# A change to a kernel

A Trainium2 kernel in Tile. Each change is traced through the code before it is run; then its result is given, and at the end why.

## The inputs

From the reference program:

~~~python
D_MODEL = 2048
BATCH = 1
SEQ = 512
DEPTH = 2
DEC_BATCH = 8
DEC_SEQ = 4
PAST_LEN = 2048
PAGE_SIZE = 128
N_ATTN_LAYERS = (DEPTH + 1) // 2
N_SSM_LAYERS = DEPTH // 2
N_HEADS = 16
N_KV_HEADS = 4
HEAD_DIM = 128
ATTN_WIDTH = N_HEADS * HEAD_DIM
KV_GROUP = N_HEADS // N_KV_HEADS
N_IDX_HEADS = 16
IDX_DIM = 64
TOPK_MAX = 256
Q_BLOCK = 128
ATTN_SPLITS = (ATTN_WIDTH, N_KV_HEADS * HEAD_DIM, N_KV_HEADS * HEAD_DIM, ATTN_WIDTH,
               N_IDX_HEADS * IDX_DIM, IDX_DIM, N_IDX_HEADS)
ATTN_IN_COLS = sum(ATTN_SPLITS)
NUM_BUCKETS = 32
MAX_EXACT = NUM_BUCKETS // 2
MAX_DISTANCE = 128
SSM_WIDTH = D_MODEL
SSM_GROUP = 16
SSM_GROUPS = SSM_WIDTH // SSM_GROUP
SSM_STATE = 64
SSM_BLOCK = 128
DT_MIN = 0.001
DT_MAX = 0.1
PLE_DIM = 256
RMS_EPS = 1e-6
kernel_name = "dsa_s5_hybrid_decode_step"
F32 = jnp.float32
~~~

The reference program's inputs, by name, type and shape:

~~~text
x_prompt: float32 [1, 512, 2048]
x_sample: float32 [8, 4, 2048]
cache_k: float32 [1, 160, 128, 4, 128]
cache_v: float32 [1, 160, 128, 4, 128]
cache_kidx: float32 [1, 160, 128, 64]
state_ssm_re: float32 [1, 8, 128, 64]
state_ssm_im: float32 [1, 8, 128, 64]
page_table: int32 [8, 16]
p_prompt: float32 [2, 1, 512, 256]
p_sample: float32 [2, 8, 4, 256]
norm_w: float32 [2, 2048]
final_norm_w: float32 [2048]
rel_bias: float32 [32, 16]
attn_w_in: float32 [1, 2048, 6224]
attn_w_out: float32 [1, 2048, 2048]
ssm_w_in: float32 [1, 2048, 4096]
ssm_lambda_re: float32 [1, 128, 64]
ssm_lambda_im: float32 [1, 128, 64]
ssm_log_dt: float32 [1, 128]
ssm_b_re: float32 [1, 128, 64, 16]
ssm_b_im: float32 [1, 128, 64, 16]
ssm_c_re: float32 [1, 128, 16, 64]
ssm_c_im: float32 [1, 128, 16, 64]
ssm_d: float32 [1, 2048]
ssm_w_glu: float32 [1, 2048, 2048]
ssm_b_glu: float32 [1, 2048]
ssm_w_out: float32 [1, 2048, 2048]
ple_norm_w: float32 [2, 2048]
ple_w_gate: float32 [2, 2048, 2048]
ple_w_proj: float32 [2, 256, 2048]
~~~

## The kernel

This version passes the check below. Parts that the changes do not touch are left out, as marked.

~~~python
import math
from contextlib import ExitStack, nullcontext
import numpy as np
import concourse.bass as bass
import concourse.tile as tile
from concourse import mybir
from concourse.bass import IndirectOffsetOnAxis, ds
from concourse._compat import with_exitstack
F32 = mybir.dt.float32
F32R = mybir.dt.float32r
BF16 = mybir.dt.bfloat16
I32 = mybir.dt.int32
AF = mybir.ActivationFunctionType
ALU = mybir.AluOpType
AX = mybir.AxisListType
PSUM = bass.MemoryType.PSUM
P = 128
D = 2048
KB = 16
SEQ = 512
NB = 8
TS = 4
T = 544
HT = 272
PAST = 2048
NPOOL = 160
NPG = 16
TOPK_P = 128
TOPK_S = 256
EPS = 1e-6
BIG = 1e30
INADM = -3.0e38
MARK = -3.4e38
QSC = 128 ** -0.5
LS = PAST + 32
def _lay_cols(a):
    k, n = a.shape
    return np.ascontiguousarray(a.reshape(k // P, P, n // P, P).transpose(2, 1, 0, 3))
def _perm1():
    order = []
    for kr in range(8):
        k = 7 - kr
        if k < 4:
            order += [SEQ + 4 * b + k for b in range(NB)]
        order += [8 * c + k for c in range(64)]
    return np.array(order)
# ... lines 47 to 86 left out
def lay_inputs(i):
# ... lines 88 to 92 left out
    out["x"] = x.T.reshape(KB, P, T)
    pp = np.stack([cat(f("p_prompt")[l], f("p_sample")[l], 256) for l in range(2)])
    pp[1] = pp[1][perm]
    out["p"] = pp.transpose(0, 2, 1).reshape(2, 2, P, T)
    out["ck"] = f("cache_k")[0].transpose(0, 3, 2, 1).reshape(NPOOL * P, 512)
    out["cv"] = f("cache_v")[0].reshape(NPOOL * P, 512)
    out["cki"] = f("cache_kidx")[0].transpose(0, 2, 1).reshape(NPOOL * 64, P)
    out["pt"] = f("page_table").reshape(1, NB * NPG)
    cols = lambda a: a.reshape(-1, KB, P).transpose(2, 1, 0)
    out["nw"] = np.concatenate([cols(f("norm_w")), cols(f("ple_norm_w")), cols(f("final_norm_w")),
                                cols(f("ssm_b_glu"))], axis=2)
    out["rb"] = f("rel_bias")
    w = f("attn_w_in")[0]
    out["wq"] = _lay_cols(w[:, :2048])
    out["wk"] = _lay_cols(w[:, 2048:2560])
    out["wv"] = _lay_cols(w[:, 2560:3072])
    out["wg"] = _lay_cols(w[:, 3072:5120])
    out["wqi"] = _lay_cols(w[:, 5120:6144])
    out["wki"] = w[:, 6144:6224].reshape(KB, P, 80).transpose(1, 0, 2)
    out["wo"] = _lay_cols(f("attn_w_out")[0])
    ws = f("ssm_w_in")[0]
    wu = ws[:, :2048].reshape(D, KB, 8, 16).transpose(0, 1, 3, 2).reshape(D, 2048)
    out["wu"] = _lay_cols(wu)
    out["wg1"] = _lay_cols(ws[:, 2048:])
    out["wglu"] = _lay_cols(f("ssm_w_glu")[0])
    out["wo1"] = _lay_cols(f("ssm_w_out")[0])
    out["wpg"] = np.stack([_lay_cols(f("ple_w_gate")[l]) for l in range(2)])
    out["wpp"] = f("ple_w_proj").reshape(2, 2, P, 4, 512).transpose(0, 3, 2, 1, 4)
    gpn = lambda a: a.reshape(64, 2, 64).transpose(1, 2, 0).reshape(P, 64)
    dupn = lambda a: np.concatenate([a.T, a.T], axis=0)
    both = lambda a: np.concatenate([gpn(a), dupn(a)], axis=1)
    ldt = np.broadcast_to(f("ssm_log_dt")[0][:, None], (P, 64))
    out["lam"] = np.stack([both(f("ssm_lambda_re")[0]), both(f("ssm_lambda_im")[0]), both(ldt)], axis=1)
    b_re, b_im = f("ssm_b_re")[0], f("ssm_b_im")[0]
    b1 = lambda a: a.reshape(64, 2, 64, 16).transpose(1, 2, 0, 3).reshape(P, 64, 16)
    out["b1"] = np.stack([b1(b_re), b1(b_im)], axis=1)
    bn = lambda a: a.transpose(1, 0, 2)
    out["b2"] = np.stack([np.concatenate([bn(b_re), bn(b_im)]), np.concatenate([bn(b_im), bn(b_re)])], axis=1)
    c_re, c_im = f("ssm_c_re")[0], f("ssm_c_im")[0]
    cn = lambda a: a.transpose(2, 0, 1)
    out["c2"] = np.stack([np.concatenate([cn(c_re), cn(c_im)]), np.concatenate([cn(c_im), cn(c_re)])], axis=1)
    dd = f("ssm_d")[0].reshape(32, 4, 16)
    d2 = np.zeros((4, 32, 32), np.float32)
    d2[:, :16, :] = dd.transpose(1, 2, 0)
    out["sd"] = d2.reshape(P, 32)
    h0 = lambda a: a[0].reshape(NB, 64, 2, 64).transpose(2, 3, 1, 0).reshape(P, 64, NB)
    out["h0"] = np.stack([h0(f("state_ssm_re")), h0(f("state_ssm_im"))], axis=1)
    out["c_a"], out["c_b"] = _consts()
    return {k: np.ascontiguousarray(v) for k, v in out.items()}
OUT_SHAPES = [(KB, P, T), (4, P, T), (4, P, T), (64, T), (2, P, 64), (2, P, 64, NB)]
def unlay_outputs(o):
    y, k, v, ki, sp, ss = o
    inv = np.empty(T, np.int64)
    inv[_perm1()] = np.arange(T)
    y = np.ascontiguousarray(y.reshape(D, T).T[inv])
    kv = lambda a: np.ascontiguousarray(a.transpose(2, 0, 1))
    k, v, ki = kv(k), kv(v), np.ascontiguousarray(ki.T)
    g = lambda a: np.ascontiguousarray(a.reshape(2, 64, 64).transpose(2, 0, 1).reshape(1, 1, P, 64))
    gs = lambda a: np.ascontiguousarray(a.reshape(2, 64, 64, NB).transpose(3, 2, 0, 1).reshape(1, NB, P, 64))
    return (y[:SEQ].reshape(1, SEQ, D), y[SEQ:].reshape(NB, TS, D),
            k[:SEQ].reshape(1, 1, SEQ, 4, P), v[:SEQ].reshape(1, 1, SEQ, 4, P), ki[:SEQ].reshape(1, 1, SEQ, 64),
            g(sp[0]), g(sp[1]),
            k[SEQ:].reshape(1, NB, TS, 4, P), v[SEQ:].reshape(1, NB, TS, 4, P), ki[SEQ:].reshape(1, NB, TS, 64),
            gs(ss[0]), gs(ss[1]))
@with_exitstack
def trunk(ctx: ExitStack, tc: tile.TileContext, a: dict, outs: list, upto: int = 99, dbg: dict = None):
    nc = tc.nc
    pe, act, dve, pool, sp = nc.tensor, nc.scalar, nc.vector, nc.gpsimd, nc.sync
    o_y, o_k, o_v, o_ki, o_sp, o_ss = outs
    dbg = dbg or {}
    def opn(st, name, bufs=1, side="left"):
        return st.enter_context(tc.tile_pool(name=name, bufs=bufs, side=side, reuse_waits="tile"))
    const = opn(ctx, "const")
    wp = opn(ctx, "wp", 3)
    xpool, tpool = [None], [None]
    plin = ctx.enter_context(tc.tile_pool(name="plin", bufs=2, space=PSUM))
    pps = ctx.enter_context(tc.tile_pool(name="pps", bufs=4, space=PSUM))
    def bank(name):
        return pps.tile([P, 512], F32, name=name, tag="ps")
    def lin2(name):
        return plin.tile([P, 2, 512], F32, name=name, tag="lin")
    def mm(out, lhsT, rhs, start, stop):
        pe.matmul(out, lhsT=lhsT, rhs=rhs, start=start, stop=stop)
    ca = const.tile([P, CA_N], F32, name="ca")
    sp.dma_start(ca, a["c_a"])
    ident = ca[:, CA_ID:CA_ID + P]
    nw = const.tile([P, KB, 6], F32, name="nw")
    sp.dma_start(nw, a["nw"])
    rstd = const.tile([P, T], F32, name="rstd")
    def halves(t):
        return t.rearrange("p (c n) -> p c n", c=2)
    rstd2 = halves(rstd)
    def new_x(pl=None):
        return ((pl or xpool[0]).tile([P, T], F32R, name="xh", tag="xh"),
                (pl or xpool[0]).tile([P, T], F32R, name="xl", tag="xl"))
    def split(x, src, wcol=None):
        xh, xl = x
        if wcol is None:
            act.activation(xh, src, AF.Copy)
            dve.tensor_tensor(xl, src, xh.bitcast(F32), op=ALU.subtract)
        else:
            act.activation(xh, src, AF.Copy, scale=wcol)
            dve.scalar_tensor_tensor(xl, src, wcol, xh.bitcast(F32), op0=ALU.mult, op1=ALU.subtract)
        return x
    def make_x(src, wcol=None, pl=None):
        return split(new_x(pl), src, wcol)
    lo_eng = [dve]
    def load_w(src, shape):
        n = shape[0] * shape[1]
        raw = wp.tile([P, 1024], F32, name="wraw", tag="wraw", bufs=2)
        hi = wp.tile([P, 1024], F32R, name="whi", tag="whi")
        lo = wp.tile([P, 1024], F32R, name="wlo", tag="wlo")
        sp.dma_start(raw[:, :n].rearrange("p (k m) -> p k m", k=shape[0]), src)
        act.activation(hi[:, :n], raw[:, :n], AF.Copy)
        lo_eng[0].tensor_tensor(lo[:, :n], raw[:, :n], hi[:, :n].bitcast(F32), op=ALU.subtract)
        return (hi[:, :n].rearrange("p (k m) -> p k m", k=shape[0]),
                lo[:, :n].rearrange("p (k m) -> p k m", k=shape[0]))
    def mm3(outs2, wh, wl, x, first, last):
        xh, xl = x
        for n, (w_, x_) in enumerate(((wh, xh), (wh, xl), (wl, xh))):
            for c in range(2):
                mm(outs2[c], w_, x_[:, c * HT:(c + 1) * HT], first and n == 0, last and n == 2)
    def linear(wsrc, X, nblk, evac, M=P, first=None):
        for m in range(nblk):
            ps = lin2("lin")
            for hf in range(2):
                wh, wl = first[hf] if first and m == 0 else load_w(wsrc(m, hf), (8, M))
                for k in range(8):
                    kk = hf * 8 + k
                    mm3([ps[:M, c, :HT] for c in range(2)], wh[:, k, :], wl[:, k, :], X[kk], kk == 0, kk == 15)
            evac(m, ps[:M, :, :HT])
            yield
    def wblk(w):
        return lambda m, hf: w[m][:, hf * 8:(hf + 1) * 8, :]
    def weave(main, side, n, drain=True):
        for i, _ in enumerate(main):
            for _ in range(n(i) if callable(n) else n):
                next(side, None)
        if drain:
            for _ in side:
                pass
    def run(gen):
        for _ in gen:
            pass
    def chain(*gens):
        for g in gens:
            yield from g
    def tmp(name):
        return tpool[0].tile([P, T], F32, name=name, tag="t")
    class Norm:
        def __init__(self, *accs):
            self.accs = accs
            self.seen = set()
        def add(self, src, which=0):
            acc, eng = self.accs[which], (dve, pool)[which]
            if which not in self.seen:
                self.seen.add(which)
                act.activation(acc, src, AF.Square)
            else:
                sq = tmp("sq")
                act.activation(sq, src, AF.Square)
                eng.tensor_tensor(acc, acc, sq, op=ALU.add)
        def rstd(self, out):
            var = self.accs[0]
            t = tmp("nr")
            for c in range(2):
                cc = slice(c * HT, (c + 1) * HT)
                ps = bank("nps")
                for i, acc in enumerate(self.accs):
                    mm(ps[:, :HT], ca[:, CA_ONE:CA_ONE + P], acc[:, cc], i == 0, i == len(self.accs) - 1)
                dve.tensor_scalar(var[:, cc], ps[:, :HT], EPS, None, op0=ALU.add)
                act.activation(out[:, cc], var[:, cc], AF.Sqrt)
                dve.reciprocal(out[:, cc], out[:, cc])
                dve.tensor_tensor(t[:, cc], out[:, cc], out[:, cc], op=ALU.mult)
                dve.tensor_tensor(t[:, cc], t[:, cc], var[:, cc], op=ALU.mult)
                dve.tensor_scalar(t[:, cc], t[:, cc], -0.5, 1.5, op0=ALU.mult, op1=ALU.add)
                dve.tensor_tensor(out[:, cc], out[:, cc], t[:, cc], op=ALU.mult)
            return out
    l0 = ctx.enter_context(ExitStack())
    up = opn(l0, "up", 17)
    def unit(name):
        return up.tile([P, T], F32, name=name, tag="u")
    dsg = tc.dram_tile([KB, P, T], F32, name="dsg")
    dh1 = tc.dram_tile([KB, P, T], F32, name="dh1")
    attn = l0.enter_context(ExitStack())
    ac = opn(attn, "ac")
    xs = ctx.enter_context(ExitStack())
    xpool[0] = opn(xs, "xp", 16, "right")
    st0 = attn.enter_context(ExitStack())
    tpool[0] = opn(st0, "tu", 3)
    ac2 = opn(st0, "ac2")
    nst = st0.enter_context(ExitStack())
    n0p = opn(nst, "n0p")
    wki = lambda m, hf: a["wki"][:, hf * 8:(hf + 1) * 8, :]
    first = [load_w(wki(0, hf), (8, 80)) for hf in range(2)]
    n0 = Norm(*[n0p.tile([P, T], F32, name=f"nacc{i}") for i in range(2)])
    X = []
    for k in range(KB):
        xu = unit("xin")
        (sp if k % 2 else act).dma_start(xu, a["x"][k])
        X.append(make_x(xu, nw[:, k, 0:1]))
        n0.add(xu, int(k % 3 == 2))
    n0.rstd(rstd)
    nst.close()
    negid = ac.tile([P, P], BF16, name="negid")
    dve.tensor_scalar(negid, ident, BIG, None, op0=ALU.mult)
    nsel = [ac.tile([P, 128 * (tt + 1)], BF16, name=f"nsel{tt}") for tt in range(4)]
    expd = ac.tile([P, 4, P], BF16, name="expd")
    nsel_s = ac.tile([P, LS], BF16, name="nsel_s")
    pti = ac.tile([P, NB * NPG], I32, name="pti")
    sp.dma_start(pti, bass.AP(tensor=a["pt"].tensor, offset=a["pt"].offset, ap=[[0, P], [1, NB * NPG]]))
    idk = ac.tile([P, NB * NPG], I32, name="idk")
    dve.tensor_scalar(idk, pti, 128.0, ca[:, CA_ROW:CA_ROW + 1], op0=ALU.mult, op1=ALU.add)
    idi = ac.tile([P, 4, NPG], I32, name="idi")
    for b2 in range(2):
        rows = slice(64 * b2, 64 * b2 + 64)
        dve.tensor_scalar(idi[rows], pti[rows].rearrange("p (r e j) -> p r e j", e=2, j=NPG)[:, :, b2], 64.0,
                          ca[rows, CA_ROW + 1:CA_ROW + 2], op0=ALU.mult, op1=ALU.add)
    dvec = tc.dram_tile([16, P, 384], F32, name="dvec")
    HS = P * 384
    kw = tmp("kw")
    kz = [ac2.tile([P, T], F32, name=f"kz{i}") for i in range(2)]
    cb = ac2.tile([P, CB_OH], F32, name="cb")
    sp.dma_start(cb, a["c_b"][:, :CB_OH])
    def tables():
        cbb = tmp("cbb")
        sp.dma_start(cbb[:, :512], a["c_b"][:, CB_EX:])
        dve.tensor_copy(expd, cbb[:, :512].rearrange("p (a b) -> p a b", a=4))
        cbb = tmp("cbb")
        sp.dma_start(cbb[:, :512], a["c_b"][:, CB_OH:CB_EX])
        dve.tensor_copy(nsel[0], cbb[:, 384:512])
        rb = ac2.tile([32, 16], F32, name="rb")
        sp.dma_start(rb, a["rb"])
        vps = bank("vps")
        mm(vps[:16, :384], rb, cbb[:32, :384], True, True)
        vec = tmp("vec")
        act.copy(vec[:16, :384], vps[:16, :384])
        sp.dma_start(dvec, vec[:16, None, :384].to_broadcast([16, P, 384]))
    pool.memset(kz[0][64:128], 0.0)
    pool.memset(kz[1][0:64], 0.0)
    def evac_ki(m, ps):
        dve.tensor_tensor(halves(kw[:80]), ps, rstd2[:80], op=ALU.mult)
        act.copy(kz[0][0:64], kw[0:64])
        sp.dma_start(kz[1][64:128], kw[0:64])
        sp.dma_start(o_ki, kw[0:64])
    run(linear(wki, X, 1, evac_ki, M=80, first=first))
    tables()
    qi = [unit(f"qi{m}") for m in range(8)]
    def evac_qi(m, ps):
        dve.tensor_tensor(halves(qi[m]), ps, rstd2, op=ALU.mult)
    prm = st0.enter_context(ExitStack())
    pq = opn(prm, "pq")
    ops = []
    W = 192
    cnt = [0]
    def pt_(name=None):
        cnt[0] += 1
        return pq.tile([P, W], F32, name=f"pq{cnt[0]}" if name is None else name)
    def tt(o, x, y, op):
        ops.append(lambda: dve.tensor_tensor(o, x, y, op=op))
        return o
    def tsc(o, x, s1, s2, op0, op1=None):
        if op1 is None:
            ops.append(lambda: dve.tensor_scalar(o, x, s1, None, op0=op0))
        else:
            ops.append(lambda: dve.tensor_scalar(o, x, s1, s2, op0=op0, op1=op1))
        return o
    MAGIC = 12582912.0
    M_, A_, S_ = ALU.mult, ALU.add, ALU.subtract
    ni = pq.tile([P, W], I32, name="ni")
    def horner(o, x, cs):
        tsc(o, x, cs[0], cs[1], M_, A_)
        for c in cs[2:]:
            tt(o, o, x, M_)
            tsc(o, o, c, None, A_)
        return o
    tn, tr, tq = pt_(), pt_(), pt_()
    def expf(o, x):
        tsc(o, x, -87.0, 88.0, ALU.max, ALU.min)
        tsc(tn, o, 1.0 / math.log(2.0), MAGIC, M_, A_)
        tsc(tn, tn, MAGIC, None, S_)
        tsc(tr, tn, -0.693359375, None, M_)
        tt(tr, tr, o, A_)
        tsc(tq, tn, 2.12194440e-4, None, M_)
        tt(tr, tr, tq, A_)
        horner(o, tr, [1.0 / math.factorial(n) for n in range(8, -1, -1)])
        tsc(tn, tn, 127.0, 8388608.0, A_, M_)
        ops.append(lambda: dve.tensor_copy(ni, tn))
        return tt(o, o, ni.bitcast(F32), M_)
    lam = pq.tile([P, 3, W], F32, name="lam")
# ... lines 383 to 402 left out
    for _ in range(2):
# ... lines 404 to 407 left out
    one = pq.tile([P, 2, W], F32, name="one")
    dve.memset(one[:, 0], 1.0)
    dve.memset(one[:, 1], 0.0)
    a1 = pq.tile([P, 2, W], F32, name="a1")
# ... lines 412 to 414 left out
    co = pq.tile([P, 2, W], F32, name="co")
# ... lines 416 to 433 left out
    def powers():
# ... lines 435 to 437 left out
        for n in range(2, 9):
            w = pq.tile([P, 2, W], F32, name="pw", bufs=3)
            dve.tensor_tensor(w[:, 0], p[:, 0], ar, op=M_)
            dve.tensor_tensor(tq, p[:, 1], ai, op=M_)
            dve.tensor_tensor(w[:, 0], w[:, 0], tq, op=S_)
            yield
            dve.tensor_tensor(w[:, 1], p[:, 0], ai, op=M_)
            dve.tensor_tensor(tq, p[:, 1], ar, op=M_)
            dve.tensor_tensor(w[:, 1], w[:, 1], tq, op=A_)
            sp.dma_start(dpw[:, :, n], w)
            if n in (4, 8):
                e3 = pq.tile([P, 3, 64], F32, name="e3")
# ... lines 450 to 452 left out
                sp.dma_start(dpa[n // 4 - 1], e3)
            yield
            p = w
    def param_ops():
        for op in ops:
            op()
            yield
        yield from powers()
    params = param_ops()
    weave(linear(wblk(a["wqi"]), X, 8, evac_qi), params, 24)
    prm.close()
    ks = st0
    vtok = ac.tile([P, 4, 512], F32, name="vtok")
    vnew = ac.tile([32, 512], F32, name="vnew")
    kT = [ac.tile([P, T], F32, name=f"kT{g}") for g in range(4)]
    qpad = ac.tile([P, NB, 4, 32], F32, name="qpad")
# ... lines 469 to 471 left out
    def prompt_scores():
        wtok, sc = [], []
        for tt in range(1, 4):
            wps = bank("wps")
            pe.transpose(wps[:, :80], kw[:80, tt * P:(tt + 1) * P], ident[:80, :80])
            w_ = ip.tile([P, 16], F32, name=f"wtok{tt}")
            act.activation(w_, wps[:, 64:80], AF.Copy, scale=1.0 / 32)
            wtok.append(w_)
        def scores(tt):
            S = P * (tt + 1)
            s = ip2.tile([P, 512], F32, name="sc")[:, :S]
            sc.append(s)
            for h in range(16):
                qps = bank("qps")
                mm(qps[:, :S], qi[h // 2][:, tt * P:(tt + 1) * P], kz[h % 2][:, :S], True, True)
                rl = ip2.tile([P, 512], F32, name="rl")
                act.activation(rl[:, :S], qps[:, :S], AF.Relu)
                wcol = wtok[tt - 1][:, h:h + 1]
                if h == 0:
                    dve.tensor_scalar(s[:, :S - P], rl[:, :S - P], wcol, None, op0=ALU.mult)
                    dve.scalar_tensor_tensor(s[:, S - P:], rl[:, S - P:S], wcol, cb[:, CB_M0:CB_M0 + P],
                                             op0=ALU.mult, op1=ALU.add)
                else:
                    dve.scalar_tensor_tensor(s, rl[:, :S], wcol, s, op0=ALU.mult, op1=ALU.add)
                if h % 2:
                    yield
        def select(tt):
            s = sc[tt - 1]
            for r in range(TOPK_P // 8):
                m8 = ip2.tile([P, 8], F32, name="m8")
                dve.max(m8, s)
                dve.match_replace(s, m8, s, MARK)
                if r % 2:
                    yield
            dve.tensor_scalar(nsel[tt], s, MARK, None, op0=ALU.is_gt)
        yield from chain(scores(1), scores(2), select(1), scores(3))
        yield "rest"
        yield from chain(select(2), select(3))
    def sample_scores():
        qbd = ip.tile([P, 4, P], F32, name="qbd")
        pool.memset(qbd, 0.0)
        qis = ip2.tile([P, 512], F32, name="rl")[:, :256].rearrange("p (m c) -> p m c", m=8)
        for m in range(8):
            pool.tensor_copy(qis[:, m, :], qi[m][:, SEQ:T])
        for h2 in range(2):
            sps = bank("sps")
            mm(sps[:, :256], cb[:, CB_S0 + h2 * P:CB_S0 + (h2 + 1) * P], qis.rearrange("p m c -> p (m c)"), True, True)
            sv = sps[:, :256].rearrange("p (m r e t) -> p r e m t", m=8, r=4, e=2)
            for b2 in range(2):
                rows = slice(64 * b2, 64 * b2 + 64)
                for pr in range(4):
                    act.copy(qbd[rows, pr, 64 * b2:64 * b2 + 64].rearrange("p (m e t) -> p e m t", m=8, e=2)[:, h2],
                             sv[rows, pr, b2])
        yield
        wps = bank("wps")
        mm(wps[:, :32], cb[:80, CB_REP:CB_REP + P], kw[:80, SEQ:T], True, True)
        wbd = ip.tile([P, 4, 32], F32, name="wbd")
        pool.memset(wbd, 0.0)
        dve.scalar_tensor_tensor(wbd[:, :, :8], wps[:, :32].rearrange("p (a b) -> p a b", a=4), 1.0 / 32,
                                 cb[:, None, CB_WM:CB_WM + 8].to_broadcast([P, 4, 8]), op0=ALU.mult, op1=ALU.mult)
        kn = ip.tile([P, 32], F32, name="kn")
        pool.tensor_tensor(kn, kz[0][:, SEQ:T], kz[1][:, SEQ:T], op=ALU.add)
        ssc = ip.tile([P, LS], F32, name="ssc")
        yield
        for c in range(5):
            n = 512 if c < 4 else 32
            acc = bank("sacc")
            for pr in range(4):
                if c < 4:
                    kt = ip2.tile([P, 512], F32, name="kit", bufs=2)
                    for j in range(4):
                        pool.indirect_dma_start(kt[:, j * P:(j + 1) * P], None, a["cki"],
                                                IndirectOffsetOnAxis(ap=idi[:, pr, 4 * c + j:4 * c + j + 1], axis=0))
                else:
                    kt = kn
                qps = bank("sqps")
                mm(qps[:, :n], qbd[:, pr, :], kt[:, :n], True, True)
                rl = ip2.tile([P, 512], F32, name="rl")
                act.activation(rl[:, :n], qps[:, :n], AF.Relu)
                mm(acc[32 * pr:32 * pr + 32, :n], wbd[:, pr, :], rl[:, :n], True, True)
                yield
            if c < 4:
                act.copy(ssc[:, c * 512:(c + 1) * 512], acc)
            else:
                dve.tensor_tensor(ssc[:, PAST:LS], acc[:, :32], cb[:, CB_SM:CB_SM + 32], op=ALU.add)
        for r in range(TOPK_S // 8):
            m8 = ip2.tile([P, 8], F32, name="m8")
            dve.max(m8, ssc)
            dve.match_replace(ssc, m8, ssc, MARK)
            yield
        dve.tensor_scalar(nsel_s, ssc, MARK, None, op0=ALU.is_gt)
    def evac_k(m, ps):
        dve.tensor_tensor(halves(kT[m]), ps, rstd2, op=ALU.mult)
        sp.dma_start(o_k[m], kT[m])
    def evac_v(m, ps):
        v = tmp("v")
        dve.tensor_tensor(halves(v), ps, rstd2, op=ALU.mult)
        sp.dma_start(o_v[m], v)
        tp = bank("vtp")
        for tt in range(4):
            pe.transpose(tp[:, tt * P:(tt + 1) * P], v[:, tt * P:(tt + 1) * P], ident)
        act.copy(vtok[:, :, m * P:(m + 1) * P], tp.rearrange("p (a b) -> p a b", a=4))
        tp = bank("vtp")
        pe.transpose(tp[:32, :P], v[:, SEQ:T], ident)
        act.copy(vnew[:, m * P:(m + 1) * P], tp[:32, :P])
    q = []
    def evac_q(h, ps):
        q.append(unit(f"q{h}"))
        dve.scalar_tensor_tensor(halves(q[h]), ps, -QSC, rstd2, op0=ALU.mult, op1=ALU.mult)
        g, r = h // 4, h % 4
        src = q[h][:, SEQ:T].rearrange("p (b e t) -> p e b t", e=2, t=4)
        dst = qpad.rearrange("p (b e) g (f t r) -> p e f g r b t", e=2, f=2, t=4)
        for e in range(2):
            pool.tensor_copy(dst[:, e, e, g, r], src[:, e])
    def idx():
        ps_, ss_ = prompt_scores(), sample_scores()
        for v in ps_:
            yield
            if v == "rest":
                break
        for _ in range(22):
            next(ss_)
            next(ps_, None)
            yield
        yield from ps_
        yield from ss_
    weave(chain(linear(wblk(a["wk"]), X, 4, evac_k), linear(wblk(a["wv"]), X, 4, evac_v),
                linear(wblk(a["wq"]), X, 16, evac_q)),
          idx(), 5)
    st0.close()
    st1 = attn.enter_context(ExitStack())
    sgo = opn(st1, "sgo")
    sgs = sgo.tile([P, KB, 32], F32, name="sgs")
    osamp = sgo.tile([P, KB, 32], F32, name="osamp")
    bS = sgo.tile([P, 256], F32, name="bS")
    bN = sgo.tile([P, 32], F32, name="bN")
# ... lines 608 to 625 left out
    def evac_gate(m, ps):
        g = tmp("g")
        dve.scalar_tensor_tensor(halves(g), ps, 0.5, rstd2, op0=ALU.mult, op1=ALU.mult)
        th = tmp("th")
        act.activation(th, g, AF.Tanh)
        dve.scalar_tensor_tensor(g, th, 1.0, g, op0=ALU.add, op1=ALU.mult)
        sp.dma_start(dsg[m], g)
        pool.tensor_copy(sgs[:, m, :], g[:, SEQ:T])
    paged = []
    def load_page(src, b, j, dst):
        col = b * NPG + j
        if j % 2 == 0:
            pool.indirect_dma_start(dst, None, src, IndirectOffsetOnAxis(ap=idk[:, col:col + 1], axis=0))
            return
        cm = tc.issue_after(paged[-8].ins) if len(paged) >= 8 else nullcontext()
        with cm:
            pg = sp.value_load(pti[0:1, col:col + 1], min_val=0, max_val=NPOOL - 1)
        paged.append(sp.dma_start(dst, src.rearrange("(n p) e -> n p e", p=P)[ds(pg, 1)].rearrange("o p e -> (o p) e")))
    def load_chunk(src, pr, c, name):
        tiles = []
        for b2 in range(2):
            t = kv(name)
            for j in range(2):
                load_page(src, 2 * pr + b2, 2 * c + j, t[:, j, :])
            tiles.append(t)
        return tiles
    def kv(name):
        return ap_.tile([P, 2, 512], F32, name=name, tag="kv", bufs=4)
    def pair(pr):
        L = ap_.tile([P, LS], F32, name="L", bufs=1)
        mx = ap_.tile([P, 8], F32, name="mx")
        nxt = load_chunk(a["ck"], pr, 0, "kt")
        for c in range(9):
            n = 256 if c < 8 else 32
            lp = bank("slp")
            cur = nxt
            if c < 7:
                nxt = load_chunk(a["ck"], pr, c + 1, "kt")
            for b2 in range(2):
                b = 2 * pr + b2
                kt = cur[b2]
                for g in range(4):
                    rhs = kt[:, :, g * P:(g + 1) * P] if c < 8 else kT[g][:, SEQ:T]
                    out = lp[32 * g:32 * g + 32, :n]
                    if c < 8:
                        out = out.rearrange("p (j s) -> p j s", j=2)
                    mm(out, qpad[:, b, g, :], rhs, b2 == 0, False)
            mm(lp[:, :n], expd[:, pr, :], nsel_s[:, c * 256:c * 256 + n], False, True)
            if c < 7:
                act.copy(L[:, c * 256:c * 256 + n], lp[:, :n])
            else:
                dve.tensor_tensor(L[:, c * 256:c * 256 + n], lp[:, :n], bS if c == 7 else bN, op=ALU.add)
            yield
        dve.tensor_reduce(mx[:, 0:1], L, axis=AX.X, op=ALU.min)
        act.activation(L, L, AF.Exp, bias=mx[:, 0:1], scale=-1.0, accum_out=mx[:, 2:3])
# ... lines 681 to 683 left out
        for c in range(9):
            tp = bank("stp")
            pt_ = ap_.tile([P, 2, P], F32, name="pt")
            if c < 8:
# ... lines 688 to 693 left out
                for b2 in range(2):
                    vt = cur[b2]
                    for j in range(2):
                        for g in range(4):
                            mm(av[b2][32 * g:32 * g + 32, :P], pt_[:, j, 32 * g:32 * g + 32],
                               vt[:, j, g * P:(g + 1) * P], c == 0 and j == 0, False)
            else:
                pe.transpose(tp[:32, :P], L[:, PAST:LS], ident)
                act.copy(pt_[:32, 0, :], tp[:32, :P])
                for b2 in range(2):
                    for g in range(4):
                        mm(av[b2][32 * g:32 * g + 32, :P], pt_[:32, 0, 32 * g:32 * g + 32],
                           vnew[:, g * P:(g + 1) * P], False, True)
            yield
        for b2 in range(2):
            ot = ap_.tile([P, 2, P], F32, name="pt")[:, 0]
# ... lines 710 to 713 left out
            act.copy(osamp.rearrange("p (g r) (b t) -> p b g r t", g=4, b=8)[:, 2 * pr + b2], src[:, b2])
        yield
    pairs = chain(*[pair(pr) for pr in range(4)])
    weave(linear(wblk(a["wg"]), X, 16, evac_gate), pairs, 4, drain=False)
    xs.close()
    st2 = ctx.enter_context(ExitStack())
    hp = opn(st2, "hp", 2, "right")
    bias = [hp.tile([P, 512], F32, name=f"bias{i}", bufs=1) for i in range(3)]
    for b in bias:
        pool.memset(b[:, :256], 0.0)
    def head(h):
# ... lines 725 to 728 left out
        sg = hp.tile([P, SEQ], F32, name="sg")
        sp.dma_start(sg, dsg[h][:, :SEQ])
        pT = hp.tile([P, 4, 512], F32, name="pT")
        st = hp.tile([P, 3, 4], F32, name="st")
        for tt in range(4):
            S = P * (tt + 1)
            if tt % 2 == 0:
                lp2 = lin2("lp")
            lp = lp2[:, tt % 2, :]
            mm(lp[:, :S], q[h][:, tt * P:(tt + 1) * P], kT[g][:, :S], True, False)
            mm(lp[:, :S], negid, nsel[tt], False, True)
            pr_ = hp.tile([P, 512], F32, name="pr", bufs=8)
            dve.tensor_tensor_reduce(pr_[:, :S], lp[:, :S], bh[:, 512 - S:], 1.0, 3.0e38, ALU.add, ALU.min,
# ... lines 742 to 750 left out
            if tt == 1:
                yield
        yield
        op = bank("op")
        for s in range(4):
# ... lines 756 to 772 left out
    XO = [make_x(q[h]) for h in range(16)]
# ... lines 774 to 778 left out
    pwr = pc.tile([P, 9, W], F32, name="pwr2")
    pwi = pc.tile([P, 9, W], F32, name="pwi2")
    co = pc.tile([P, 2, W], F32, name="co2")
# ... lines 782 to 788 left out
    sd = pc.tile([P, 32], F32, name="sd")
# ... lines 790 to 793 left out
    z16 = pc.tile([16, 112], F32, name="z16")
# ... lines 795 to 800 left out
    def ssm_matrices():
        kall = None
        for m in range(16):
            g4 = slice(4 * m, 4 * m + 4)
            b1 = pw.tile([P, 2, 4, 16], F32, name="b1")
            sp.dma_start(b1, a["b1"][:, :, g4])
            bb = pw.tile([P, 2, 4, 16], F32, name="bb")
            tb = pw.tile([P, 4, 16], F32, name="tb")
# ... lines 809 to 815 left out
            mt = pw.tile([P, 2, 4, P], F32, name="mt", bufs=1)
            tm = pw.tile([P, 4, P], F32, name="tm_", bufs=1)
# ... lines 818 to 829 left out
            mo = pw.tile([P, 2, 4, P], F32, name="mo", bufs=1)
# ... lines 831 to 838 left out
            b2 = pw.tile([P, 2, 8, 16], F32, name="b2")
            sp.dma_start(b2, a["b2"][:, :, g8])
            c2 = pw.tile([P, 2, 8, 16], F32, name="c2")
            sp.dma_start(c2, a["c2"][:, :, g8])
            b8 = pw.tile([P, 9, 16], F32, name="b8")
            t8 = pw.tile([P, 8, 16], F32, name="t8")
# ... lines 845 to 849 left out
            cat_ = pw.tile([P, 8, 9, 16], F32, name="cat", bufs=1)
            tct = pw.tile([P, 9, 16], F32, name="tct")
# ... lines 852 to 857 left out
            if m % 8 == 0:
                kall = pc.tile([P, 16, P], F32, name="kall")
            kp = bank("kp")
            for g in range(8):
                i, qq = g % 4, g // 4
                mm(kp[32 * i:32 * i + 32, qq * P:(qq + 1) * P],
                   b8.rearrange("p g j -> p (g j)")[:, 16 * g:16 * g + 32],
                   cat_[:, g, 0:8, :].rearrange("p k j -> p (k j)"), True, True)
            q0 = 2 * (m % 8)
            act.copy(kall[:, q0:q0 + 2, :], kp[:, :256].rearrange("p (q c) -> p q c", q=2))
# ... lines 868 to 870 left out
            if m % 8 == 7:
                for i in range(4):
                    for kr in range(8):
                        n = (kr + 1) * 16
                        off = (64 * (m // 8) + i) * P * P + kr * 2048 + (7 - kr) * 16
                        sp.dma_start(bass.AP(tensor=dT.tensor, offset=dT.offset + off,
                                             ap=[[P, 16], [4 * P * P, 16], [1, n]]),
                                     kall[32 * i:32 * i + 16, :, :n])
            yield
    n1 = Norm(tmp("nacc"))
    h1 = []
    def evac_o(m, ps):
        xu = unit("xr")
        sp.dma_start(xu, a["x"][m])
        dve.tensor_tensor(halves(xu), ps, halves(xu), op=ALU.add)
        n1.add(xu)
        h1.append(xu)
    matrices = ssm_matrices()
    weave(linear(wblk(a["wo"]), XO, 16, evac_o), matrices, 1, drain=False)
    if "h1" in dbg:
        for m in range(16):
            sp.dma_start(dbg["h1"][m], h1[m])
    if upto <= 1:
        return
    def ple(l, hin, ncol, emit, side=iter(())):
        nm = emit["norm"]
        Xh = [make_x(hin[k], nw[:, k, ncol:ncol + 1]) for k in range(KB)]
        pxs = ctx.enter_context(ExitStack())
        pxp = opn(pxs, "pxp", 2)
        px = []
        for k in range(2):
            pu = tmp("pu")
            sp.dma_start(pu, a["p"][l, k])
            px.append(make_x(pu, pl=pxp))
        r2 = halves(nm.rstd(tmp("rstd")))
        proj = [None]
        def evac(m, ps):
            if m % 4 == 0:
                proj[0] = load_w(a["wpp"][l, m // 4], (2, 512))
            wh, wl = proj[0]
            cs = slice((m % 4) * P, (m % 4 + 1) * P)
            pps_ = [bank("pp") for _ in range(2)]
            for k in range(2):
                mm3([t[:, :HT] for t in pps_], wh[:, k, cs], wl[:, k, cs], px[k], k == 0, k == 1)
            g = tmp("pg")
            dve.scalar_tensor_tensor(halves(g), ps, 0.5, r2, op0=ALU.mult, op1=ALU.mult)
            act.activation(g, g, AF.Tanh)
            for c in range(2):
                cc = slice(c * HT, (c + 1) * HT)
                dve.scalar_tensor_tensor(g[:, cc], g[:, cc], 1.0, pps_[c][:, :HT], op0=ALU.add, op1=ALU.mult)
            emit["out"](m, g, hin[m])
        weave(linear(wblk(a["wpg"][l]), Xh, 16, evac), side, 1)
        pxs.close()
    n2 = Norm(tmp("nacc"))
    h2 = []
    def out0(m, g, h):
        hn = unit("h2")
        hv = hn[:, 0:256].rearrange("p (k c) -> p k c", k=4)
        gv = g[:, :SEQ].rearrange("p (c k) -> p k c", k=8)
        iv = h[:, :SEQ].rearrange("p (c k) -> p k c", k=8)
        dve.scalar_tensor_tensor(hv, gv[:, 7:3:-1], 0.5, iv[:, 7:3:-1], op0=ALU.mult, op1=ALU.add)
        hv = hn[:, 256:544].rearrange("p (k c) -> p k c", k=4)
        dve.scalar_tensor_tensor(hv[:, :, 8:], gv[:, 3::-1], 0.5, iv[:, 3::-1], op0=ALU.mult, op1=ALU.add)
        gv = g[:, SEQ:].rearrange("p (b k) -> p k b", k=4)
        iv = h[:, SEQ:].rearrange("p (b k) -> p k b", k=4)
        dve.scalar_tensor_tensor(hv[:, :, :8], gv[:, 3::-1], 0.5, iv[:, 3::-1], op0=ALU.mult, op1=ALU.add)
        n2.add(hn)
        h2.append(hn)
        sp.dma_start(dh1[m], hn)
    ple(0, h1, 2, {"norm": n1, "out": out0}, matrices)
    pre.close()
    if "h2" in dbg:
        for m in range(16):
            sp.dma_start(dbg["h2"][m], h2[m])
    if upto <= 2:
        return
    X = [make_x(h2[k], nw[:, k, 1:2]) for k in range(KB)]
    ss = ctx.enter_context(ExitStack())
    n2.rstd(rstd)
    f0.close()
    l0.close()
    sc_ = opn(ss, "sc")
    tpool[0] = opn(ss, "tu3", 4)
    sw = opn(ss, "sw", 2)
    Hh = [sc_.tile([P, 2, 32, 73], F32, name=f"Hb{i}") for i in range(2)]
    h0c = sc_.tile([P, 2, 64, NB], F32, name="h0c")
    Sh = [sc_.tile([P, 2, 32, NB], F32, name=f"Ss{i}") for i in range(2)]
    sp.dma_start(h0c, a["h0"])
    for i in range(2):
        pool.tensor_copy(Hh[i][:, :, :, 0:8], h0c[:, :, 32 * i:32 * i + 32])
        pool.memset(Hh[i][:, :, :, 8:9], 0.0)
    A4, A8 = sc_.tile([P, 3, 64], F32, name="A4"), sc_.tile([P, 3, 64], F32, name="A8")
    sp.dma_start(A4, dpa[0])
    sp.dma_start(A8, dpa[1])
    dus = tc.dram_tile([KB, P, 8, 80], F32, name="dus")
    zt = sc_.tile([P, KB, 8], F32, name="zt")
    pool.memset(zt, 0.0)
    for kr in range(8):
        off = kr * 10240 + (72 if kr >= 4 else 0)
        sp.dma_start(bass.AP(tensor=dus.tensor, offset=dus.offset + off, ap=[[80, P], [P * 640, KB], [1, 8]]), zt)
    def evac_u(m, ps):
        u = tmp("u")
        dve.tensor_tensor(halves(u), ps, rstd2, op=ALU.mult)
        base = dus.offset + m * P * 640
        dst = lambda off, kr0, n: bass.AP(tensor=dus.tensor, offset=base + kr0 * 10240 + off,
                                          ap=[[80, P], [10240, 4], [1, n]])
        lo = u[:, 0:256].rearrange("p (k c) -> p k c", k=4)
        hi = u[:, 256:544].rearrange("p (k c) -> p k c", k=4)
        sp.dma_start(dst(8, 0, 64), lo)
        sp.dma_start(dst(0, 4, 72), hi)
        sp.dma_start(dst(72, 0, 8), hi[:, :, :8])
        uR = sw.tile([P, 8, 80], F32, name="uR")
        sp.dma_start(uR, dus[m])
        mi = sw.tile([P, 2, 4, P], F32, name="mi")
        sp.dma_start(mi, dmi[m])
        for ri in range(2):
            sb = bank("sb")
            for gp in range(4):
                for e in range(2):
                    mm(sb[64 * e:64 * e + 64, gp * 72:(gp + 1) * 72], mi[:, ri, gp, 64 * e:64 * e + 64],
                       uR[:, 2 * gp + e, 8:80], True, True)
            sv = sb[:, :288].rearrange("p (g c) -> p g c", g=4)
            mg = slice(4 * (m % 8), 4 * (m % 8) + 4)
            act.copy(Hh[m // 8][:, ri, mg, 9:73], sv[:, :, :64])
            act.copy(Sh[m // 8][:, ri, mg, :], sv[:, :, 64:72])
    dhs = tc.dram_tile([P, P, 72], F32, name="dhs")
    def scan(i):
        Hb, Ss = Hh[i], Sh[i]
        gs = slice(32 * i, 32 * i + 32)
        for c in range(9, 72):
            t1 = sw.tile([P, 2, 32], F32, name="t1")
            t2 = sw.tile([P, 2, 32], F32, name="t2")
            dve.tensor_tensor(t1, A8[:, 0:1, gs].to_broadcast([P, 2, 32]), Hb[:, :, :, c], op=ALU.mult)
            dve.tensor_tensor(t2, A8[:, 1:3, gs], Hb[:, ::-1, :, c], op=ALU.mult)
            dve.tensor_tensor(t1, t1, t2, op=ALU.add)
            dve.tensor_tensor(Hb[:, :, :, c + 1], Hb[:, :, :, c + 1], t1, op=ALU.add)
            yield
        for ri in range(2):
            for e in range(2):
                sp.dma_start(bass.AP(tensor=dhs.tensor, offset=dhs.offset + (64 * i + e) * P * 72 + ri * 64 * 72,
                                     ap=[[72, 64], [2 * P * 72, 32], [1, 72]]),
                             Hb[64 * e:64 * e + 64, ri, :, 0:72])
        fin = sc_.tile([P, 2, 32], F32, name=f"fin{i}")
        dve.tensor_copy(fin, Hb[:, :, :, 72])
        sp.dma_start(o_sp.rearrange("r p g -> p r g")[:, :, gs], fin)
        for ri in range(2):
            t1 = tmp("st1")[:, :256].rearrange("p (g b) -> p g b", b=NB)
            dve.tensor_tensor(t1, A4[:, 0, gs, None].to_broadcast([P, 32, NB]), h0c[:, ri, gs], op=ALU.mult)
            dve.tensor_tensor(Ss[:, ri], Ss[:, ri], t1, op=ALU.add)
            dve.tensor_tensor(t1, A4[:, 1 + ri, gs, None].to_broadcast([P, 32, NB]), h0c[:, 1 - ri, gs], op=ALU.mult)
            dve.tensor_tensor(Ss[:, ri], Ss[:, ri], t1, op=ALU.add)
        sp.dma_start(o_ss.rearrange("r p g b -> p r g b")[:, :, gs].rearrange("p r g b -> p r (g b)"),
                     Ss.rearrange("p r g b -> p r (g b)"))
        yield
    scan0, scan1 = scan(0), scan(1)
    weave(linear(wblk(a["wu"]), X, 16, evac_u), scan0, lambda i: 8 if i >= 7 else 0, drain=False)
    dy = tc.dram_tile([KB, P, T], F32, name="dy")
    def outputs(m):
        uR = sw.tile([P, 8, 80], F32, name="uR")
        sp.dma_start(uR, dus[m])
        hR = sw.tile([P, 8, 72], F32, name="hR")
        sp.dma_start(hR, dhs[8 * m:8 * m + 8].rearrange("g p c -> p g c"))
        tm = sw.tile([P, 8, P], F32, name="tm")
        sp.dma_start(tm, dT[8 * m:8 * m + 8].rearrange("g p c -> p g c"))
        cm = sw.tile([P, 8, P], F32, name="cm")
        sp.dma_start(cm, dca[m])
        yt = sw.tile([72, 8, P], F32, name="yt")
        for hf in range(2):
            yb = bank("yb")
            for gi in range(4):
                g = 4 * hf + gi
                mm(yb[:72, gi * P:(gi + 1) * P], uR[:, g, 0:72], tm[:, g, :], True, False)
                mm(yb[:72, gi * P:(gi + 1) * P], hR[:, g, :], cm[:, g, :], False, True)
            act.copy(yt.rearrange("p k (g j) -> p g k j", g=8)[:, 4 * hf:4 * hf + 4],
                     yb[:72, :].rearrange("p (g k j) -> p g k j", g=4, k=8))
        yu = tmp("yu")
        for part in range(2):
            tb = bank("ytp")
            for i in range(4):
                k = 7 - (4 * part + i)
                pe.transpose(tb[:, i * 72:(i + 1) * 72], yt[:, k, :], ident[:72, :72])
            tv = tb[:, :288].rearrange("p (k c) -> p k c", k=4)
            if part == 0:
                act.copy(yu[:, 0:256].rearrange("p (k c) -> p k c", k=4), tv[:, :, 8:])
            else:
                act.copy(yu[:, 256:544].rearrange("p (k c) -> p k c", k=4), tv)
        t = tmp("yg")
        act.activation(t, yu, AF.Square)
        dve.tensor_scalar(t, t, 0.044715, 1.0, op0=ALU.mult, op1=ALU.add)
        dve.tensor_tensor(t, t, yu, op=ALU.mult)
        act.activation(t, t, AF.Tanh, scale=math.sqrt(2.0 / math.pi))
        dve.scalar_tensor_tensor(yu, t, 1.0, yu, op0=ALU.add, op1=ALU.mult)
        sp.dma_start(dy[m], yu)
    def evac_g1(m, ps):
        g = tmp("g")
        dve.scalar_tensor_tensor(halves(g), ps, 0.5, rstd2, op0=ALU.mult, op1=ALU.mult)
        th = tmp("th")
        act.activation(th, g, AF.Tanh)
        dve.scalar_tensor_tensor(g, th, 1.0, g, op0=ALU.add, op1=ALU.mult)
        sp.dma_start(dsg[m], g)
    for i, _ in enumerate(linear(wblk(a["wg1"]), X, 16, evac_g1)):
        for _ in range(8):
            next(scan0, None) if i == 0 else next(scan1, None)
        if i == 0:
            run(scan0)
            for _ in range(8):
                next(scan1, None)
        if i >= 9:
            run(scan1)
        outputs(i)
    ss.close()
    l1 = ctx.enter_context(ExitStack())
    up = opn(l1, "up1", 17)
    tpool[0] = opn(l1, "tu4", 8)
    XY = []
    for k in range(KB):
        yu = tmp("yl")
        sp.dma_start(yu, dy[k])
        XY.append(make_x(yu))
    bh = const.tile([P, KB], F32, name="bh")
    dve.tensor_scalar(bh, nw[:, :, 5], 0.5, None, op0=ALU.mult)
    z = []
    def evac_glu(m, ps):
        sg = tmp("sgl")
        sp.dma_start(sg, dsg[m])
        yu = tmp("yl")
        sp.dma_start(yu, dy[m])
        u = unit("z")
        act.activation(halves(u), ps, AF.Tanh, bias=bh[:, m:m + 1], scale=0.25)
        dve.scalar_tensor_tensor(u, u, 1.0, yu, op0=ALU.add, op1=ALU.mult)
        dve.scalar_tensor_tensor(u, u, 0.25, sg, op0=ALU.mult, op1=ALU.mult)
        z.append(u)
    run(linear(wblk(a["wglu"]), XY, 16, evac_glu))
    XZ = [make_x(z[k]) for k in range(KB)]
    n3 = Norm(tmp("nacc"))
    h3 = []
    def evac_o1(m, ps):
        hu = unit("h3")
        sp.dma_start(hu, dh1[m])
        dve.tensor_tensor(halves(hu), ps, halves(hu), op=ALU.add)
        n3.add(hu)
        h3.append(hu)
    run(linear(wblk(a["wo1"]), XZ, 16, evac_o1))
    n4 = Norm(tmp("nacc"))
    h4 = []
    def out1(m, g, h):
        dve.scalar_tensor_tensor(h, g, 0.5, h, op0=ALU.mult, op1=ALU.add)
        n4.add(h)
        h4.append(h)
    ple(1, h3, 3, {"norm": n3, "out": out1})
    rf = n4.rstd(tmp("rstd"))
    for m in range(16):
        dve.scalar_tensor_tensor(h4[m], h4[m], nw[:, m, 4:5], rf, op0=ALU.mult, op1=ALU.mult)
        sp.dma_start(o_y[m], h4[m])
def kernel(**inputs):
    import concourse.bacc as _bacc
    from concourse.bass_utils import run_bass_kernel_spmd as _run
    nc = _bacc.Bacc("TRN2", target_bir_lowering=False, num_devices=1)
    arrays, args = {}, {}
    for name, v in lay_inputs(inputs).items():
        arrays[f"in_{name}_dram"] = v
        args[name] = nc.dram_tensor(f"in_{name}_dram", v.shape, mybir.dt.from_np(v.dtype), kind="ExternalInput").ap()
    outs = [nc.dram_tensor(f"out_{i}_dram", s, F32, kind="ExternalOutput").ap() for i, s in enumerate(OUT_SHAPES)]
    with tile.TileContext(nc) as tc:
        trunk(tc, args, outs)
    r = _run(nc, [arrays], core_ids=[0])
    return unlay_outputs([np.asarray(r.results[0][f"out_{i}_dram"]) for i in range(len(OUT_SHAPES))])
~~~

## The check

Each version is built for the chip and then run in the instruction-level simulator with its race detector on. The run must end, and the outputs must be finite and agree with the reference within bounds. A version can fail by a data race, a semaphore race, a deadlock, NaN or inf, wrong values, a read of memory that it has not written, or a refusal by the build. The simulator fills memory that was never written with NaN and refuses most reads of bytes that still belong to an earlier tile. Tile gives a tile its slot at its first write; tiles of one tag take their slots in the order in which the code first writes them, while other ready work may be reordered; a deadlock over slots is found when the kernel is built.

## Change 1, to the kernel above

~~~diff
--- before.py
+++ after.py
@@ -220,14 +220,19 @@
                 for k in range(8):
                     kk = hf * 8 + k
                     mm3([ps[:M, c, :HT] for c in range(2)], wh[:, k, :], wl[:, k, :], X[kk], kk == 0, kk == 15)
-            evac(m, ps[:M, :, :HT])
-            yield
+                    if kk == 15:
+                        evac(m, ps[:M, :, :HT])
+                    if kk % 4 == 3:
+                        yield
     def wblk(w):
         return lambda m, hf: w[m][:, hf * 8:(hf + 1) * 8, :]
-    def weave(main, side, n, drain=True):
+    def weave(main, side, rate, drain=True):
+        due = 0.0
         for i, _ in enumerate(main):
-            for _ in range(n(i) if callable(n) else n):
+            due += rate(i) / 4 if callable(rate) else rate / 4
+            while due >= 1.0:
                 next(side, None)
+                due -= 1.0
         if drain:
             for _ in side:
                 pass
@@ -1023,7 +1028,7 @@
                      Ss.rearrange("p r g b -> p r (g b)"))
         yield
     scan0, scan1 = scan(0), scan(1)
-    weave(linear(wblk(a["wu"]), X, 16, evac_u), scan0, lambda i: 8 if i >= 7 else 0, drain=False)
+    weave(linear(wblk(a["wu"]), X, 16, evac_u), scan0, lambda i: 8 if i >= 31 else 0, drain=False)
     dy = tc.dram_tile([KB, P, T], F32, name="dy")
     def outputs(m):
         uR = sw.tile([P, 8, 80], F32, name="uR")
@@ -1069,6 +1074,9 @@
         dve.scalar_tensor_tensor(g, th, 1.0, g, op0=ALU.add, op1=ALU.mult)
         sp.dma_start(dsg[m], g)
     for i, _ in enumerate(linear(wblk(a["wg1"]), X, 16, evac_g1)):
+        if i % 4 != 3:
+            continue
+        i //= 4
         for _ in range(8):
             next(scan0, None) if i == 0 else next(scan1, None)
         if i == 0:
~~~

### Trace

1. The diff, hunk by hunk.
 - `linear`: the yield after each block becomes a yield at `kk % 4 == 3`. That gives four yields per block, at kk = 3, 7, 11, 15, with `evac` called inside the k loop at `kk == 15`. It touches tag `lin` (2 slots of 2 PSUM banks) and the `whi`/`wlo`/`wraw` tags, whose tiles now stay live across a yield.
 - `weave`: a fractional counter `due` replaces the integer count. It touches the interleaving of `params`, `idx`, `pairs`, `matrices` and `scan0`.
 - `wu` weave: the threshold goes from 7 to 31. It touches `Hh[0]`, `Sh[0]`, tag `t` and `sw`.
 - `wg1` loop: three of four yields are skipped and `i //= 4`. It touches `scan0`, `scan1`, `outputs`, `dhs` and `dus`.

2. `linear`, by hand. m = 0, hf = 0: `load_w`, then mm3 for kk 0..3, yield 0; kk 4..7, yield 1. hf = 1: kk 8..11, yield 2; kk 12..15, then `evac(0, …)`, yield 3. Start is still `kk == 0 and n == 0`, and stop is still `kk == 15 and n == 2`. `kk == 15` is met exactly once per m, and `evac` follows mm3 in that same iteration, so the evacuation reads a finished group. A block ends at index 4m+3. For 16 blocks there are 64 yields, the last at index 63. With `M=80` and `first`, `run(linear(wki, …))` simply walks four yields. Closed.

3. Could a side matmul emitted in the middle of a main accumulation group disturb that group? A first matmul clears written-bits over its whole bank and the quadrants it writes, as the Trainium skill's PSUM page states, so sharing a bank would matter. The main group sits in `plin.tile([P, 2, 512])`, one bank for each c. Side matmuls in `idx`, `pair` and `ssm_matrices` write `bank(...)`, which comes from `pps`. The pools hold 2×2 + 4 = 8 banks, all separate. The only printed side user of `lin2` is `head`, which runs after the `wg` weave. The groups stay apart.

4. `due` with real rates. `params`: 24/4 = 6 per yield, 32 yields, 192 steps as before, then drained. `idx`: 5/4 = 1.25, giving 1, 1, 1, 2 per block; 96 yields make 120, drained. `pairs`: 4/4 = 1, 64 steps as before. `matrices`: 0.25, so one step at each block's end, 16 over `wo`, then the `ple` weave, drained. All these fractions are exact in binary, so no step is lost to rounding. `next(side, None)` on an exhausted generator does no harm, and `due` still falls by 1.

5. Side steps now come before the first `evac`. Does any side read what the main's `evac` writes?
 - `params` uses `lam`, `pq` tiles and `tq`; `evac_qi` writes `qi`. They are disjoint.
 - `idx` reads `qi`, `kz`, `kw`, `cb` and `idi`, all emitted before this weave: `kz` by `evac_ki`, `qi` by the `wqi` weave. `evac_k/v/q` write `kT`, `vtok`, `vnew`, `q` and `qpad`, which the printed `idx` does not read.
 - `pair` reads `qpad`, `kT`, `vnew`, `nsel_s`, `expd`, `bS` and `bN`. The first four are finished in the previous weave or before it, `expd` by `tables()`, while the writes of `bS` and `bN` are left out, ahead of this weave in code. `evac_gate` writes `sgs` and `dsg`. Lines of `pair` near `osamp` are left out, but under the old order pair 0 also finished around block 4, with most of `sgs` still unwritten.
 - `ssm_matrices` reads `pwr`, `pwi`, `co` and weights; `evac_o` writes `h1`. Disjoint in the printed lines.

 So no printed read moved ahead of its writer.

6. Slots: can shifted phases exceed a tag's bufs? The tag `ps` has four.
 - In `sample_scores`, `acc` lives across `yield`; each `sqps` is freed by its Relu. If `evac_v` falls there, its two `vtp` tiles are used one after the other: the first is copied to `vtok` and the second to `vnew`. Live demand is `sacc` plus at most one `vtp`, below 4 in code order.
 - `evac_v` depends on `lin`, which waits on weights and X and not on the side, so no cycle forms.
 - In `pair`, `av` holds two across yields, and `stp` takes one that is copied out before the yield; `evac_gate` takes no bank.
 - `ple`'s `evac` takes two `pp`; `ssm_matrices` yields only at the end of an m, with its printed bank `kp` already copied.

 No code-order moment needs a fifth.

7. Weight tiles across a yield. `whi` and `wlo` have 3 slots. At a mid-block yield the pair for one hf is live. The side generators as printed never call `load_w`; only `ple`'s `evac` does, from the main itself, where `proj` holds one slot over four blocks just as before, leaving two for the alternating halves. The order of `load_w` calls is unchanged, since evac(m) still follows the hf = 1 load of m and precedes the hf = 0 load of m+1. That tag's sequence is identical.

8. Tag `t`. In `wu`, `evac_u` takes one and the end of `scan` takes `st1` twice; bufs 4, and each is released by the DVE adds or the DMAs. In `wg`, `evac_gate` uses g and th with 3 slots, and the printed `pair` uses no `tmp`. Closed.

9. `wu` weave. Is `scan0` started before `Hh[0]` is full? `evac_u(7)` is emitted at kk = 15 of block 7, just before yield index 31. `rate(31)` = 8, so `due` = 2.0 and two steps run. `evac_u(0..7)` have filled `Hh[0]` columns 9..72 in all 32 groups and `Sh[0]`. Count: indices 31..63 are 33 yields × 2 = 66 steps. `scan` has 63 loop yields plus one, 64 in all. Its epilogue, with the `dhs` stores, comes out on the 64th step, inside the weave. A middle trip, index 47 (block 11), is at step 34; the next evacuations write `Hh[1]`, a separate tile.

10. `wg1` loop. Indices 0, 1, 2 are skipped; index 3 gives i = 0, where `run(scan0)` ends at once and `scan1` gets 8. For i = 1..7 there are 8 more each, 64 by i = 7, so `scan1`'s epilogue precedes `outputs(8)`, which reads `dhs[64:72]`. Rebinding `i` does not affect `enumerate`. `outputs(i)` follows `evac_g1(i)` as before. `outputs(15)` comes at index 63. Correct.

11. The page loads. `paged[-8].ins` and `value_load` depend on the order within `pair` only, and that sequence is untouched; only the weight DMAs on `sp` fall between them differently. `kv` slots are freed by the side's own matmuls, which wait on nothing later in the main. No cycle appears.

12. One remainder. `pairs` has 9 + 9 + 1 = 19 steps four times, 76 by the printed yields, so about 12 remain after `wg`. They are consumed in the left-out region around `head`. A `weave` call there over a main that is not `linear` would now run at a quarter rate. The printed lines do not show one, so it stays a residual doubt.

13. Weighing. No printed access loses its producer, no bank is shared, and step totals match or suffice. The riskiest new access is `scan0` reading `Hb[:, :, :, c + 1]`, closed by `8 if i >= 31 else 0` falling after `evac_u(7)`. The forecast is that the check will be passed, with the unseen consumer of `pairs` as the main risk.

Verdict before the run: it passes the check (chance of passing: 85 in 100).

### Result

The version passed the check.

## Why change 1 passed

A near version read memory that it had not written, or went out of bounds:

~~~text
RuntimeError: Attempt to read data for sbuf tensor Hb0_16666 (id: 1537) accessed memory that's potentially conflicting with
  - h2_15325 (line 279, id: 1415)
  - h2_15461 (line 279, id: 1424)
  - h2_16011 (line 279, 
~~~

From that version to this one:

~~~diff
--- before.py
+++ after.py
@@ -230,5 +230,5 @@
         due = 0.0
         for i, _ in enumerate(main):
-            due += rate(i // 4) / 4 if callable(rate) else rate / 4
+            due += rate(i) / 4 if callable(rate) else rate / 4
             while due >= 1.0:
                 next(side, None)
@@ -1029,5 +1029,5 @@
         yield
     scan0, scan1 = scan(0), scan(1)
-    weave(linear(wblk(a["wu"]), X, 16, evac_u), scan0, lambda i: 8 if i >= 7 else 0, drain=False)
+    weave(linear(wblk(a["wu"]), X, 16, evac_u), scan0, lambda i: 8 if i >= 31 else 0, drain=False)
     dy = tc.dram_tile([KB, P, T], F32, name="dy")
     def outputs(m):
~~~

The weakest place is the start of `scan0` in the `wu` weave. `scan` reads `Hb[:, :, :, c]` and `Hb[:, :, :, c + 1]` over all 32 groups of a half, and those groups are filled four at a time by `evac_u(0)` to `evac_u(7)`. With four yields per block, block 7 yields at indices 28 to 31, and `evac(m, ps[:M, :, :HT])` runs at kk = 15, just before index 31. `8 if i >= 31 else 0` on the raw index therefore starts two steps only after the last four groups are written.

The near version used `rate(i // 4)` with `i >= 7`, which is true from index 28. Two steps then ran at each of 28, 29 and 30, six in all, before `evac_u(7)` was emitted. Groups 28 to 31 of `Hb0` were still unfilled from column 9 on (columns 0 to 8 are set earlier by `pool`), so their bytes belonged to earlier tiles. The message names `Hb0` and `h2` tiles, which fits; that the reader was the scan's add or multiply is likely, since no instruction is named.

The rule, taken from the code and the message, is that code order decides what a read sees: Tile cannot make it wait for a write emitted later. The first kernel yielded once per block, after `evac`, so `i >= 7` was safe.

The trace in hindsight. Step 9 decided it: it places the first scan step at index 31, after `evac_u(7)`, and its counts hold (33 yields, 66 steps, 64 needed). Recounted, the step counts of the trace hold, but three remarks are false. Step 1 counts `wraw` among the tiles live across a yield, yet it is read only inside `load_w`, before any yield. Step 5 opens with side steps coming before the first `evac`, which does not hold for `matrices`, whose first step comes at index 3, nor for `scan0`. Step 11 says that only the weight DMAs on `sp` fall differently among the page loads, yet the store `sp.dma_start(dsg[m], g)` of `evac_gate` moves among them too. None of the three changes the verdict.

Step 8 rests on left-out lines. Its "g and th with 3 slots" fits the printed `tu` pool of `st0`, which `st0.close()` ends before the `wg` weave; the pool used there is not printed. Step 5 partly rests on unseen lines for `bS` and `bN`, and says so. The doubt in step 12, about who consumes the remaining 12 steps of `pairs`, did no damage in the simulator; the pass says nothing of the chip.

To carry over. When a generator is made to yield more often than it evacuates, convert every index threshold to the new unit, or skip the extra yields and divide the index as the `wg1` loop does, and check that the first side step falls after the last evacuation it reads.
